# A change to a kernel

A Trainium2 kernel in raw Bass. Each change is traced through the code before it is run; then its result is given, and at the end why.

## The inputs

From the reference program:

~~~python
D_MODEL = 1024
BATCH = 1
SEQ = 256
DEPTH = 2
DEC_BATCH = 8
DEC_SEQ = 1
PAST_LEN = 256
PAGE_SIZE = 128
N_META = 16
N_EVEN = (DEPTH + 1) // 2
N_ODD = DEPTH // 2
D_SSM = D_MODEL // 2
SSM_GROUP = 16
N_SSM_GROUPS = D_SSM // SSM_GROUP
SSM_STATE = 64
N_HEADS = 8
HEAD_DIM = 64
D_ATT = N_HEADS * HEAD_DIM
N_IDX_HEADS = 8
IDX_DIM = 64
TOPK_MAX = 256
QBLOCK = 64
ROPE_THETA = 10000.0
POOL_WINDOWS = (2, 4, 8, 16)
POOL_GROUP_DIM = D_MODEL // len(POOL_WINDOWS)
POOL_HIST = max(POOL_WINDOWS) - 1
D_FF = 2816
N_EXPERTS = 8
TOP_K_EXPERTS = 2
D_FF_EXPERT = 3584
EPS = 1e-6
SPLITS = (D_SSM, D_SSM + D_ATT, D_SSM + 2 * D_ATT, D_SSM + 3 * D_ATT,
          D_SSM + 3 * D_ATT + N_IDX_HEADS * IDX_DIM,
          D_SSM + 3 * D_ATT + N_IDX_HEADS * IDX_DIM + IDX_DIM)
D_IN0 = SPLITS[-1] + N_IDX_HEADS
kernel_name = "hybrid_s5_dsa_pool_moe_step"
~~~

The reference program's inputs, by name, type and shape:

~~~text
x_prompt: float32 [1, 256, 1024]
x_sample: float32 [8, 1, 1024]
cache_k: float32 [1, 20, 128, 8, 64]
cache_v: float32 [1, 20, 128, 8, 64]
cache_kidx: float32 [1, 20, 128, 64]
page_table: int32 [8, 2]
state_ssm_re: float32 [1, 8, 32, 64]
state_ssm_im: float32 [1, 8, 32, 64]
state_pool: float32 [1, 8, 15, 1024]
meta_tokens: float32 [16, 1024]
norm_mix0: float32 [1, 1024]
w_in0: float32 [1, 1024, 2632]
q_norm: float32 [1, 64]
k_norm: float32 [1, 64]
ssm_lambda_re: float32 [1, 32, 64]
ssm_lambda_im: float32 [1, 32, 64]
ssm_log_dt: float32 [1, 32]
ssm_b_re: float32 [1, 32, 64, 16]
ssm_b_im: float32 [1, 32, 64, 16]
ssm_c_re: float32 [1, 32, 16, 64]
ssm_c_im: float32 [1, 32, 16, 64]
ssm_d: float32 [1, 512]
ssm_w_glu: float32 [1, 512, 512]
w_out0: float32 [1, 1024, 1024]
norm_ffn0: float32 [1, 1024]
ffn_w_gate: float32 [1, 1024, 2816]
ffn_w_up: float32 [1, 1024, 2816]
ffn_w_down: float32 [1, 2816, 1024]
norm_mix1: float32 [1, 1024]
pool_w: float32 [1, 4, 256, 256]
pool_scale: float32 [1, 1024]
norm_ffn1: float32 [1, 1024]
router_w: float32 [1, 1024, 8]
moe_w_gate: float32 [1, 8, 1024, 3584]
moe_w_up: float32 [1, 8, 1024, 3584]
moe_w_down: float32 [1, 8, 3584, 1024]
~~~

## The kernel

This version passes the check below. Parts that the changes do not touch are left out, as marked.

~~~python
import math
from contextlib import ExitStack
import numpy as np
import concourse.bass as bass
from concourse import mybir
F32 = mybir.dt.float32
I32 = mybir.dt.int32
U32 = mybir.dt.uint32
F32R = mybir.dt.float32r
ALU = mybir.AluOpType
ACT = mybir.ActivationFunctionType
AX = mybir.AxisListType
P = 128
D = 1024
C = D // P
NP_ = 272
NB = 8
T = NP_ + NB
TC = 3
TCN = [128, 128, 24]
QN = [128, 128, 16]
KN = [128, 256, 272]
H = 8
HD = 64
# ... lines 25 to 27 left out
FF = 2816
FT = FF // P
FE = 3584
NE = 8
FC = FE // 512
# ... lines 33 to 36 left out
SLOT = 4096
SLOTS = 3
RING = 7
# ... lines 40 to 47 left out
PARAM_COLS = [("g_mix0", C), ("g_ffn0", C), ("g_mix1", C), ("g_ffn1", C), ("pool_scale", C),
# ... lines 49 to 52 left out
    at, out = 0, {}
# ... lines 54 to 58 left out
PARAM_AT, PARAM_N = offsets(PARAM_COLS)
# ... lines 60 to 113 left out
BANKS = 7
def fill_order():
# ... lines 116 to 134 left out
        f += [("cT", b, 0), ("cT", b, 1)]
    f += ["spT", "sself", "satt"]
    f += [("wout", c) for c in range(C)] + ["norm1"]
    for i in range(FT):
# ... lines 139 to 147 stand in the diff
    return [(h, kc) for h in range(heads * i, heads * (i + 1)) for kc in range(t + 1)]
PT_FILLS = [2, 4, 1]
FILLS = fill_order()
FILL_NO = {name: n for n, name in enumerate(FILLS)}
SAMPLE_BANK = 7
def bank_of(name):
    return SAMPLE_BANK if name in ("sscore", "slogit") else FILL_NO[name] % BANKS
def bank_uses(name):
    if name in ("sscore", "slogit"):
# ... lines 157 to 169 stand in the diff
PLACES = 7
AHEAD = 5
FF_PLACES = 4
FF_AHEAD = 3
FF_BLOCKS = 2 * FT
PASS_UNITS = []
for _j in range(FC):
    PASS_UNITS += [("gate", _j), ("up", _j)] + ([("down", _j - 1)] if _j else [])
PASS_UNITS += [("down", FC - 1)]
PASS_BLOCKS = [(kind, j, q) for kind, j in PASS_UNITS for q in range(4)]
NBLK = len(PASS_BLOCKS)
# ... lines 181 to 186 stand in the diff
        def sem(name):
            if name not in sems:
                sems[name] = ctx.enter_context(nc.semaphore(name))
            return sems[name]
        def sb(name, n, dt=F32):
# ... lines 192 to 207 stand in the diff
        bank_full = [sem(f"bank{b}_full") for b in range(8)]
        bank_free = [sem(f"bank{b}_free") for b in range(8)]
        slot_full = [sem(f"slot{s}_full") for s in range(SLOTS + 1)]
        def const(name):
            at, n = CONST_AT[name]
            return consts[:, at:at + n]
        def param(name):
            at, n = PARAM_AT[name]
            return params[:, at:at + n]
        def carve(tensor, start):
            at = [start]
            def take(n):
                v = tensor[:, at[0]:at[0] + n]
                at[0] += n
                return v
            return take, at
        x3 = xT[:, :].rearrange("p (c t) -> p c t", c=C)
        h3 = hT[:, :].rearrange("p (c t) -> p c t", c=C)
        ycat = h3
        ident, ones, iota = const("ident"), const("ones"), const("iota")
# ... lines 228 to 232 left out
        tk, _ = carve(small, 0)
# ... lines 234 to 243 left out
        cur = tk(6)
        rt = [tk(24) for _ in range(8)]
        f16 = [tk(NJ) for _ in range(14)]
        tk, at = carve(low, 0)
# ... lines 248 to 263 left out
        tk, at = carve(ring, m1)
# ... lines 265 to 278 left out
        tk, at = carve(ring, m1)
# ... lines 280 to 292 left out
        tk, at = carve(low, 0)
# ... lines 294 to 296 left out
        tk, at = carve(low, FT * T + C * T + 6 * T)
        pl = tk(C * T).rearrange("p (c t) -> p c t", c=C)
        hist = tk(C * NB * 15).rearrange("p (c b r) -> p c b r", c=C, b=NB)
        assert at[0] <= M2, at
# ... lines 301 to 325 stand in the diff
        over, ranko = tk(16), tk(16)
        oh = tk(4 * 16).rearrange("p (k e) -> p k e", k=4)
        prod = tk(TC * 4 * 16).rearrange("p (t k e) -> p t k e", t=TC, k=4)
        idxf = tk(TC * 8).rearrange("p (t e) -> p t e", t=TC)
        oh1, oh2 = [tk(TC * NE).rearrange("p (t e) -> p t e", t=TC) for _ in range(2)]
# ... lines 331 to 337 stand in the diff
            eng.wait_ge(bank_full[bank_of(name)], bank_uses(name))
        def emptied(eng, name):
            eng.wait_ge(bank_free[bank_of(name)], bank_uses(name))
        def pass_filled(eng, name, i):
            b = PASS_BANK[name]
            eng.wait_ge(bank_full[b], FIRST_FILL[b] + len(PASS_FILLS[b]) * i + PASS_FILL_AT[name] + 1)
# ... lines 344 to 349 stand in the diff
            return bank_free[bank_of(name)]
        def ps(name):
            return bank[bank_of(name)]
        def view(slot, width):
# ... lines 354 to 370 left out
        def _(sp):
            def to_slot(n, dst, src):
                sp.dma_start(dst, src).then_inc(slot_full[slot_of(n)], 16)
            def load_unit(n):
# ... lines 375 to 377 left out
                elif n >= len(MIXER_UNITS):
                    sp.wait_ge(sem("mixer_over"), 1)
                w_in = a["w_in"].rearrange("(c p) n -> p c n", p=P)
                cols = {"u": 0, "q": 512, "k": 1024, "v": 1536, "qi": 2048}
# ... lines 382 to 403 left out
            for n in range(len(MIXER_UNITS)):
                load_unit(n)
                if n == 0:
                    sp.dma_start(pages[0:1, :], a["page_table"]).then_inc(sem("pages_in"), 16)
                    sp.wait_ge(sem("x_in"), 16)
# ... lines 409 to 432 left out
            for b in range(2, NB):
                sp.wait_ge(sem("values_used"), b - 1)
# ... lines 435 to 437 left out
            def expert_half(e, after, h):
                kind, j = PASS_UNITS[h // 2]
                k, s = h % 2, h % PLACES
                if kind == "down":
                    f = 4 * j + 2 * k
                    src = a["moe_down"].rearrange("e (f p) n -> p (e f) n", p=P)[:, bass.ds(e * (FE // P) + f, 2), :]
                else:
                    src = a["moe_" + kind][bass.ds(e, 1), k * 512:(k + 1) * 512, j * 512:(j + 1) * 512].rearrange(
                        "o (c p) n -> p (o c) n", p=P)
                dst = raw_w[:, s * 2 * BLOCK:(s + 1) * 2 * BLOCK].rearrange(
                    "p (c n) -> p c n", n=BLOCK if kind == "down" else 512)
                if after is not None:
                    sp.wait_ge(sem("low_ready"), after[0] + (after[1] + 2 * (h - PLACES) + 2))
                sp.dma_start(dst, src).then_inc(sem(f"raw{s}_full"), 16)
# ... lines 452 to 466 left out
            sp.wait_ge(sem("passes_ready"), 1)
            n_pass = sp.value_load(exp_i[0:1, PASSES:PASSES + 1], min_val=NE, max_val=PASSES)
            with sp.If(n_pass > NE):
                with sp.Fori(NE, n_pass) as i:
# ... lines 471 to 480 stand in the diff
            sp.wait_ge(sem("ki_out"), 16 * TC)
            sp.wait_ge(sem("state_out"), 16 * 2)
            sp.wait_ge(sem("pool_out"), 16 * 2)
            sp.wait_ge(sem("pool_old_out"), 16)
        @block.gpsimd
        def _(pool):
# ... lines 487 to 511 left out
            for t in range(TC):
                pool.dma_start(o["kidx"][t * P:t * P + TCN[t], :], z3["kid"][0:TCN[t], t, 0:HD]).then_inc(sem("ki_out"), 16)
            pool.wait_ge(sem("qk_ready"), 2)
            for t in range(TC):
                for n in ("k", "v"):
                    if n == "v":
                        emptied(pool, ("v", t))
                    pool.dma_start(o[n][t * P:t * P + TCN[t], :], z3[n][0:TCN[t], t, :]).then_inc(sem("kv_out"), 16)
# ... lines 520 to 527 left out
        def _(pe):
            mm = nc.tensor.matmul
            def open_fill(name):
                if bank_uses(name) > 1:
                    pe.wait_ge(bank_free[bank_of(name)], bank_uses(name) - 1)
                return ps(name)
# ... lines 534 to 615 left out
            for t in range(TC):
                emptied(pe, ("qiT", t))
                for h in range(H):
                    half = slice(HD * (h % 2), HD * (h % 2) + HD)
# ... lines 620 to 649 left out
            for t in range(TC):
                nq = QN[t]
                emptied(pe, ("qT", t))
                for h in range(H):
                    half = slice(HD * (h % 2), HD * (h % 2) + HD)
# ... lines 655 to 700 left out
            for b in range(NB):
                pe.wait_ge(sem(f"cv_in{b % 2}"), 32 * (b // 2 + 1))
                for c in range(4):
                    cols = slice(b * H + 2 * c, b * H + 2 * c + 2)
# ... lines 705 to 708 left out
                last.then_inc(full("satt") if b == NB - 1 else sem("values_used"), 1)
            for co in range(C):
# ... lines 711 to 724 left out
                last.then_inc(full(("wout", co)), 1)
            norm_sums(1)
            for f in range(FT):
                for k, kind in enumerate(("gate", "up")):
# ... lines 729 to 732 left out
                    for c in range(C):
                        if n == 0:
                            pe.wait_ge(sem("xs_low"), c + 1)
                        first = mm(out[:, 0:T], w[0][:, c, :], xs[:, 0, c, :], start=(c == 0), stop=False)
                        if c == 0:
                            first.then_inc(sem("ff_begun"), 1)
                        mm(out[:, 0:T], w[0][:, c, :], xs[:, 1, c, :], start=False, stop=False)
                        last = mm(out[:, 0:T], w[1][:, c, :], xs[:, 0, c, :], start=False, stop=(c == C - 1))
                    last.then_inc(full((kind, f)), 1)
            for co in range(C):
# ... lines 743 to 749 left out
                last.then_inc(full(("down", co)), 1)
            norm_sums(2)
            pe.wait_ge(sem("normed"), 3 * C)
            for i in range(2):
# ... lines 754 to 756 left out
                last.then_inc(full(("pnew", i)), 1)
            unit_there("pool")
            w = unit("pool", 256)
            for co in range(C):
# ... lines 761 to 763 left out
                for c in (2 * g, 2 * g + 1):
                    last = mm(out[:, 0:T], w[:, c, (co % 2) * P:(co % 2) * P + P], pl[:, c, :],
                              start=(c == 2 * g), stop=(c == 2 * g + 1))
# ... lines 767 to 773 stand in the diff
                        for q in range(4):
# ... lines 775 to 787 stand in the diff
                for u in range(min(t + 1, TC)):
# ... lines 789 to 797 stand in the diff
                    b = PASS_BANK[name]
                    pe.wait_ge(bank_free[b], FIRST_FILL[b] + len(PASS_FILLS[b]) * i + PASS_FILL_AT[name])
                    return bank[b]
                def pfull(name):
                    return bank_full[PASS_BANK[name]]
                def split_mm(outs, n, xs):
# ... lines 804 to 806 left out
                    for hi, lo, out, cols, start, stop in xs:
                        first = mm(out, hi, place[:, s, 0, cols], start=start, stop=False)
                        if not begun:
                            first.then_inc(sem("blocks_begun"), 1)
# ... lines 811 to 813 left out
                        if stop:
                            last.then_inc(outs, 1) if not isinstance(outs, dict) else last.then_inc(outs[cols.start], 1)
# ... lines 816 to 825 left out
                def hidden_T(j):
                    out = open_pass(("hT", j))
                    pass_emptied(pe, ("up", j), i)
# ... lines 829 to 846 stand in the diff
                    else:
                        out = open_pass((kind, j))
                    for q in range(4):
                        if kind == "down":
                            down_block(j, q)
                        else:
                            split_mm(pfull((kind, j)), PASS_BLOCK_AT[(kind, j, q)],
                                     [(xg4[:, 0, c, :], xg4[:, 1, c, :], out[:, :], slice(512 * (c % 2), 512 * (c % 2) + 512),
                                       c == 0, c == C - 1) for c in (2 * q, 2 * q + 1)])
# ... lines 856 to 876 stand in the diff
            first = PARAM_AT["h0r"][0]
            act.dma_start(params[:, 0:first], a["params"][:, 0:first]).then_inc(sem("params_in"), 16)
            act.dma_start(xT[:, :], a["x"]).then_inc(sem("x_in"), 16)
            act.dma_start(consts[:, :], a["consts"]).then_inc(sem("consts_in"), 16)
            act.dma_start(params[:, first:], a["params"][:, first:]).then_inc(sem("mats_in"), 16)
            def squares(k, ready):
                for c in range(C):
                    ready(c)
                    A(sq[:, c, :], x3[:, c, :], ACT.Square).then_inc(sem("squares"), 1)
            def root(k):
                filled(act, f"norm{k}")
                A(std, ps(f"norm{k}")[:, 0:T], ACT.Sqrt, bias=eps, scale=1.0 / D).then_inc(free(f"norm{k}"), 1)
            def copy_out(name, dst, src=None, n=512, inc=True, scale=1.0):
                ins = A(dst, ps(name)[:, 0:n] if src is None else src, ACT.Copy, scale=scale)
                if inc:
                    ins.then_inc(free(name), 1)
# ... lines 893 to 897 left out
            A(cn, cang, ACT.Sin).then_inc(sem("sincos"), 1)
# ... lines 899 to 902 left out
            for name in FILLS[FILL_NO[("qi", 0)]:FILL_NO[("qiT", 0)]]:
                if name == "kw":
# ... lines 905 to 910 left out
                    A(z3["wi"][0:24, 2, :], kw[0:24, 2, HD:HD + H], ACT.Copy, scale=H ** -0.5).then_inc(free(name), 1)
# ... lines 912 to 926 left out
            for k, ss in enumerate((qss, kss)):
                act.wait_ge(sem("qk_squares"), k + 1)
                A(ss, ss, ACT.Sqrt, bias=eps, scale=1.0 / HD).then_inc(sem("qk_roots"), 1)
# ... lines 930 to 958 left out
            for t in range(TC):
# ... lines 960 to 964 left out
                for i in range(PT_FILLS[t]):
# ... lines 966 to 969 left out
                    else:
                        src = ps(name)[:, 0:384].rearrange("p (h k q) -> p h k q", h=H, k=TC)
                        dst = pT[t].rearrange("p (h k q) -> p h k q", h=H, k=TC)
# ... lines 973 to 985 left out
            A(sprob[0:64, :], ps("slogit")[0:64, 0:SK], ACT.Exp, bias=snm[0:64, :], scale=HD ** -0.5,
              accum_out=srs[0:64, :]).then_inc(free("slogit"), 1)
# ... lines 988 to 1009 left out
            for c in range(C):
                act.wait_ge(sem("normed"), C + c + 1)
                A(xs[:, 0, c, :], h3[:, c, :], ACT.Copy).then_inc(sem("xs_high"), 1)
            for f in range(FT):
# ... lines 1014 to 1019 left out
                A(ffa[:, f % 2, :], ps(("gate", f))[:, 0:T], ACT.Silu).then_inc(free(("gate", f)), 1)
# ... lines 1021 to 1024 left out
                copy_out(("pnew", i), pnew[0:23, i * 512:(i + 1) * 512], ps(("pnew", i))[0:23, :])
            emptied(act, ("pnew", 1))
            act.dma_start(o["pool_p"], pnew[0:15, :]).then_inc(sem("pool_out"), 16)
            act.dma_start(o["pool_s"][:, 14, :], pnew[15:23, :]).then_inc(sem("pool_out"), 16)
# ... lines 1029 to 1042 stand in the diff
                def take(name, dst, src):
                    pass_filled(act, name, i)
                    A(dst, src, ACT.Copy).then_inc(bank_free[PASS_BANK[name]], 1)
                def high_part(n):
# ... lines 1047 to 1051 left out
                    A(place[:, s, 0, :], raw_w[:, at:at + BLOCK], ACT.Copy).then_inc(sem("high_ready"), 1)
                def high_copy(name, dst, src):
                    pass_filled(act, name, i)
                    A(dst, src, ACT.Copy).then_inc(sem("high_copied"), 1)
# ... lines 1056 to 1066 stand in the diff
                    if kind == "gate" and q == 3:
                        if j >= 2:
                            pass_emptied(act, ("up", j - 2), i)
# ... lines 1070 to 1083 stand in the diff
            done = [0]
            def link(ins):
                done[0] += 1
                ins.then_inc(sem("dve_step"), 1)
                dve.wait_ge(sem("dve_step"), done[0])
            def norm(k, g):
                emptied(dve, f"norm{k}")
                link(nc.vector.reciprocal(rs, std))
                for c in range(C):
                    STT(h3[:, c, :], x3[:, c, :], g[:, c:c + 1], rs, ALU.mult, ALU.mult).then_inc(sem("normed"), 1)
# ... lines 1094 to 1121 left out
            TS(cang, s2, lim, -lim, ALU.min, ALU.max).then_inc(sem("angles"), 1)
# ... lines 1123 to 1175 left out
            def rope(v, heads):
                n = TC * heads * 32
                t1, t2, t3 = [rtmp[:, k * n:(k + 1) * n].rearrange("p (t h d) -> p t h d", t=TC, h=heads) for k in range(3)]
                cs, sn_ = [w.unsqueeze(2).to_broadcast([P, TC, heads, 32]) for w in (cos3, sin3)]
# ... lines 1180 to 1218 left out
            for out, terms in ((0, ((lbr, h0r, None), (lbi, h0i, ALU.subtract), (fr_, raw[:, :, 0, :], ALU.add),
# ... lines 1220 to 1222 left out
                for n, (f, v, op) in enumerate(terms):
                    link(TT(t8[0] if n == 0 else t8[1], v, wide(f, NB), ALU.mult))
                    if n:
                        dst = hs[:, :, out, :] if n == 3 else t8[0]
# ... lines 1227 to 1253 left out
            for hh in range(2):
                half = slice(HD * hh, HD * hh + HD)
# ... lines 1256 to 1312 left out
            for hh in range(2):
                half = slice(HD * hh, HD * hh + HD)
# ... lines 1315 to 1318 left out
            for t in range(TC):
# ... lines 1320 to 1327 left out
                cols = slice(H * t, H * t + H)
# ... lines 1329 to 1340 left out
            TS(dself[0:64, :], const("m24")[0:64, :], sprob[0:64, PAST:SK], None, ALU.mult).then_inc(sem("sample_probs"), 1)
# ... lines 1342 to 1344 left out
            nc.vector.tensor_copy(ycat[HD:P, 4:8, NP_:T], sv[HD:P, :, :, 1]).then_inc(free("satt"), 1)
            def add_residual(name, c):
                filled(dve, (name, c))
                TT(x3[:, c, :], x3[:, c, :], ps((name, c))[:, 0:T], ALU.add).then_inc(free((name, c)), 1)
            def ff_low(n):
                f, k = n // 2, n % 2
                dve.wait_ge(sem("ff_high_ready"), n + 1)
                high, low_ = [place[:, n % FF_PLACES, half, :].rearrange("p (c m) -> p c m", c=C) for half in range(2)]
                TT(low_, unit(f"ffn{f // 2}", 256)[:, k * C:(k + 1) * C, (f % 2) * P:(f % 2) * P + P],
                   high.bitcast(F32), ALU.subtract).then_inc(sem("ff_low_ready"), 1)
# ... lines 1355 to 1359 left out
            for c in range(C):
                dve.wait_ge(sem("xs_high"), c + 1)
                TT(xs[:, 1, c, :], h3[:, c, :], xs[:, 0, c, :].bitcast(F32), ALU.subtract).then_inc(sem("xs_low"), 1)
            dve.wait_ge(sem("kv_out"), 16 * 2 * TC)
            for f in range(FT):
# ... lines 1365 to 1369 left out
                TT(hff[:, f, :], ffa[:, f % 2, :], ps(("up", f))[:, 0:T], ALU.mult).then_inc(free(("up", f)), 1)
# ... lines 1371 to 1385 left out
            for g, w in enumerate(WINDOWS):
                cs = slice(2 * g, 2 * g + 2)
# ... lines 1388 to 1393 left out
                STT(pl[:, cs, NP_:T], pl[:, cs, NP_:T], 1.0 / w, h3[:, cs, NP_:T], ALU.mult,
                    ALU.subtract).then_inc(sem("pooled"), 1)
            for c in range(C):
                filled(dve, ("pool", c))
# ... lines 1398 to 1403 stand in the diff
            nc.vector.tensor_copy(lgt[:, 0:2, :], rl[:, 0:2, :])
            nc.vector.tensor_copy(lgt[0:24, 2, :], rl[0:24, 2, :]).then_inc(free("router"), 1)
            emptied(dve, "router")
            iu = idx_u.rearrange("p (t e) -> p t e", t=TC)
# ... lines 1408 to 1413 left out
            TT(g12[:, 0, :], m8r[:, :, 1], m8r[:, :, 0], ALU.subtract).then_inc(sem("router_gap"), 1)
            link(nc.vector.tensor_copy(idxf, iu))
            e8 = iota[:, 0:NE].unsqueeze(1).to_broadcast([P, TC, NE])
            TT(oh1, e8, idxf[:, :, 0:1].to_broadcast([P, TC, NE]), ALU.is_equal)
            link(TT(oh2, e8, idxf[:, :, 1:2].to_broadcast([P, TC, NE]), ALU.is_equal))
# ... lines 1419 to 1424 stand in the diff
            link(TT(g12[:, 3, :], g12[:, 1, :], g12[:, 2, :], ALU.mult))
            link(TT(oh1, oh1, g12[:, 2, :].unsqueeze(2).to_broadcast([P, TC, NE]), ALU.mult))
            link(TT(oh2, oh2, g12[:, 3, :].unsqueeze(2).to_broadcast([P, TC, NE]), ALU.mult))
            link(TT(gate, oh1, oh2, ALU.add))
            filled(dve, "rank")
            rp = ps("rank")[:, 0:4 * NE].rearrange("p (t e) -> p t e", t=4)
# ... lines 1431 to 1435 left out
            nc.vector.tensor_tensor_scan(ranko, ones[:, 0:16], over, 0.0, ALU.mult, ALU.add).then_inc(free("rank"), 1)
            emptied(dve, "rank")
            for k in range(4):
                link(STT(oh[:, k, :], ranko, float(k + 1), over, ALU.is_equal, ALU.mult))
            for b in range(2):
# ... lines 1441 to 1447 stand in the diff
                link(nc.vector.tensor_reduce(dst[:, NE:PASSES, :].rearrange("p i t -> p t i"), prod, AX.X, ALU.add))
                link(nc.vector.tensor_copy(dst[:, 0:NE, :].rearrange("p e t -> p t e"), first))
            link(TT(prod[:, 0, :, :], const("ecol").unsqueeze(1).to_broadcast([P, 4, 16]), oh, ALU.mult))
            link(nc.vector.tensor_copy(pexp[:, 0:NE], iota[:, 0:NE]))
            link(nc.vector.tensor_reduce(pexp[:, NE:PASSES], prod[:, 0, :, :], AX.X, ALU.add))
# ... lines 1453 to 1490 stand in the diff
                        pass_emptied(dve, ("gate", j), i)
                        pass_filled(dve, ("up", j), i)
                        if j >= 2:
# ... lines 1494 to 1509 stand in the diff
        return v.reshape(-1, P).T
    x = np.concatenate([i["meta_tokens"], i["x_prompt"][0], i["x_sample"][:, 0]], axis=0)
    p = np.zeros((P, PARAM_N), f)
    def put(name, v):
        at, n = PARAM_AT[name]
# ... lines 1515 to 1569 left out
~~~

## The check

Each version is built for the chip and then run in the instruction-level simulator with its race detector on. The run must end, and the outputs must be finite and agree with the reference within bounds. A version can fail by a data race, a semaphore race, a deadlock, NaN or inf, wrong values, a read of memory that it has not written, or a refusal by the build. The simulator fills memory that was never written with NaN and refuses most reads of bytes that still belong to an earlier tile. The race detector takes semaphore waits and drains, with what follows from them, as order. Queue order serves between TensorE's matmuls and transposes, except in the row-tile case below; on another engine it does not order a compute instruction's write after an earlier compute instruction's read, whatever the distance. It also counts as data races, when nothing orders them, two engines on one PSUM bank and 32-partition quadrant, reads included; two matmuls from different row tiles of one tiling mode into one bank and quadrant; and two Pool instructions in which different Q7 cores both read or both write the same 16 partitions, the cores being counted from each operand's start partition. A wait on an engine's compute instruction covers its earlier compute instructions. Most reads of SBUF or PSUM bytes last written under another tensor's name are refused, padding included.

## Change 1, to the kernel above

~~~diff
--- before.py
+++ after.py
@@ -139,9 +139,8 @@
         f += [("gate", i), ("up", i)]
     f += [("down", c) for c in range(C)] + ["norm2", ("pnew", 0), ("pnew", 1)]
     f += [("pool", c) for c in range(C)] + ["norm3"]
-    f += [("h2n", t, i) for t in range(TC) for i in range(2)]
-    f += [("xn", t, i) for t in range(TC) for i in range(2)]
-    f += ["router", "rank"]
+    f += ["router"] + [("h2n", t, i) for t in range(TC) for i in range(2)]
+    f += ["rank"] + [("xn", t, i) for t in range(TC) for i in range(2)]
     return f
 def prob_blocks(t, i):
     heads = H // PT_FILLS[t]
@@ -157,13 +156,15 @@
         return 1 if name == "sscore" else 2
     return FILL_NO[name] // BANKS + 1
 PASS_FILLS = [[("gate", j) for j in range(0, FC, 2)], [("up", j) for j in range(0, FC, 2)],
-              [("gate", j) for j in range(1, FC, 2)], [("up", j) for j in range(1, FC, 2)],
-              [("gather", 1)] + [("hT", j) for j in range(FC)] + [("scatter", k) for k in (1, 3, 5)],
+              [("gate", j) for j in range(1, FC, 2)] + [("gather", 1)], [("up", j) for j in range(1, FC, 2)],
+              [("scatter", 1), ("scatter", 3), ("hT", 0), ("scatter", 5)] + [("hT", j) for j in range(1, FC)],
               [("y", 0)], [("y", 1)],
-              [("gather", 0), "pickT"] + [("scatter", k) for k in (0, 2, 4)]]
+              [("scatter", k) for k in (0, 2, 4)] + ["pickT", ("gather", 0)]]
 PASS_BANK = {name: b for b, names in enumerate(PASS_FILLS) for name in names}
 PASS_FILL_AT = {name: k for names in PASS_FILLS for k, name in enumerate(names)}
-FIRST_FILL = [sum(bank_of(n) == b for n in FILLS) for b in range(BANKS)] + [2]
+BEFORE_FILL = [sum(bank_of(n) == b for n in FILLS) for b in range(BANKS)] + [2]
+AHEAD_FILLS = {PASS_BANK[name]: 1 for name in (("gather", 0), ("gather", 1), ("y", 0), ("y", 1))}
+FIRST_FILL = [n + AHEAD_FILLS.get(b, 0) for b, n in enumerate(BEFORE_FILL)]
 PASSES_EXTRA = 4
 PASSES = NE + PASSES_EXTRA
 BLOCK = 1024
@@ -181,6 +182,9 @@
 PASS_BLOCK_AT = {b: n for n, b in enumerate(PASS_BLOCKS)}
 PASS_HALVES = NBLK // 2
 RAW_USES = PASS_HALVES // PLACES
+HIGH_ORDER = ([("y", 0), ("y", 1)] + [("hT", j) for j in range(FC - 1)] + [("gather", 0), ("gather", 1)]
+              + [("hT", FC - 1)])
+HIGH_AT = {name: k for k, name in enumerate(HIGH_ORDER)}
 def hybrid_step(nc, a, o):
     with ExitStack() as ctx:
         sems = {}
@@ -192,16 +196,21 @@
             return ctx.enter_context(nc.sbuf_tensor(name, [P, n], dt))
         consts = sb("consts", CONST_N)
         M2 = 14100
-        low = sb("low", M2)
         small = sb("small", 1300)
         small_i = sb("small_i", 64, I32)
         expo = sb("expo", NJ, I32)
         with ExitStack() as early:
-            params, xT, hT, ring = [early.enter_context(nc.sbuf_tensor(name, [P, n], F32)) for name, n in (
-                ("params", PARAM_N), ("xT", C * T), ("hT", C * T), ("ring", RING * SLOT))]
+            low, params, xT, hT, ring = [early.enter_context(nc.sbuf_tensor(name, [P, n], F32)) for name, n in (
+                ("low", M2), ("params", PARAM_N), ("xT", C * T), ("hT", C * T), ("ring", RING * SLOT))]
+        hnr = sb("hnr", 2 * TC * D, F32R)
+        pickr = sb("pickr", TC * P, F32R)
+        pickTr = sb("pickTr", TC * P, F32R)
+        LATE_N = M2 - 2 * TC * D - 2 * TC * P
+        late = sb("late", LATE_N)
         xgr = sb("xgr", 2 * C * P, F32R)
         hbr = sb("hbr", 2 * 2 * 512, F32R)
-        sb("under_hT", PARAM_N + 2 * C * T - 2 * C * P - 2 * 2 * 512)
+        ybr = sb("ybr", 2 * D, F32R)
+        sb("under_hT", PARAM_N + 2 * C * T - 2 * C * P - 2 * 2 * 512 - 2 * D)
         raw_w = sb("raw_w", PLACES * 2 * BLOCK)
         split = sb("split", PLACES * 2 * BLOCK, F32R)
         bank = [ctx.enter_context(nc.psum_tensor(f"bank{b}", [P, 512], F32)) for b in range(8)]
@@ -301,25 +310,22 @@
         ext = low[:, 2 * C * NP_:2 * C * NP_ + C * NB * 16].rearrange("p (c b r) -> p c b r", c=C, b=NB)
         pnew = low[:, FT * T + C * T + 2 * T:FT * T + C * T + 2 * T + D]
         assert 2 * C * NP_ + C * NB * 16 <= FT * T and D <= 4 * T
-        tk, at = carve(low, 0)
-        hn = tk(TC * D).rearrange("p (t d) -> p t d", t=TC)
+        hn4 = hnr[:, :].rearrange("p (r t d) -> p r t d", r=2, t=TC)
+        pick = pickr[:, :].rearrange("p (t s) -> p t s", t=TC)
+        yb3 = ybr[:, :].rearrange("p (r d) -> p r d", r=2)
+        tk, at = carve(late, 0)
         acc = tk(TC * D).rearrange("p (t d) -> p t d", t=TC)
-        assert at[0] <= FT * T
-        tk, at = carve(low, FT * T)
         xg4 = xgr[:, :].rearrange("p (h c s) -> p h c s", h=2, c=C)
         hb5 = hbr[:, :].rearrange("p (r h f s) -> p r h f s", r=2, h=2, f=4)
         place = split[:, :].rearrange("p (s h n) -> p s h n", s=PLACES, h=2)
         xs = split[:, FF_PLACES * 2 * BLOCK:FF_PLACES * 2 * BLOCK + 2 * C * T].rearrange(
             "p (h c t) -> p h c t", h=2, c=C)
         assert FF_PLACES * 2 * BLOCK + 2 * C * T <= PLACES * 2 * BLOCK
-        pick = tk(TC * P).rearrange("p (t s) -> p t s", t=TC)
-        pickT = tk(T)
         th = tk(2 * 512).rearrange("p (r k) -> p r k", r=2)
         hb = tk(2 * 512).rearrange("p (r k) -> p r k", r=2)
-        yb = tk(D)
         sel, gate, slot_v, rk = [tk(TC * NE).rearrange("p (t e) -> p t e", t=TC) for _ in range(4)]
-        pslot = tk(PASSES * TC).rearrange("p (i t) -> p i t", i=PASSES)
-        pgate = tk(PASSES * TC).rearrange("p (i t) -> p i t", i=PASSES)
+        pslot = tk((PASSES + 1) * TC).rearrange("p (i t) -> p i t", i=PASSES + 1)
+        pgate = tk((PASSES + 1) * TC).rearrange("p (i t) -> p i t", i=PASSES + 1)
         pexp = tk(PASSES)
         cand = tk(TC * 16).rearrange("p (t b e) -> p t b e", t=TC, b=2)
         gcand = tk(TC * 16).rearrange("p (t b e) -> p t b e", t=TC, b=2)
@@ -331,7 +337,7 @@
         lgt = tk(TC * NE).rearrange("p (t e) -> p t e", t=TC)
         m8r = tk(TC * 8).rearrange("p (t e) -> p t e", t=TC)
         g12 = tk(4 * TC).rearrange("p (k t) -> p k t", k=4)
-        assert at[0] <= M2, at
+        assert at[0] <= LATE_N, at
         exp_i, idx_u = small_i[:, 0:PASSES + 1], small_i[:, 16:40].bitcast(U32)
         pages = small_i[:, 48:64]
         def filled(eng, name):
@@ -344,6 +350,14 @@
         def pass_emptied(eng, name, i):
             b = PASS_BANK[name]
             eng.wait_ge(bank_free[b], FIRST_FILL[b] + len(PASS_FILLS[b]) * i + PASS_FILL_AT[name] + 1)
+        def past_filled(eng, name, i):
+            b = PASS_BANK[name]
+            assert PASS_FILL_AT[name] == len(PASS_FILLS[b]) - 1
+            eng.wait_ge(bank_full[b], FIRST_FILL[b] + len(PASS_FILLS[b]) * i)
+        def past_emptied(eng, name, i):
+            b = PASS_BANK[name]
+            assert PASS_FILL_AT[name] == len(PASS_FILLS[b]) - 1
+            eng.wait_ge(bank_free[b], FIRST_FILL[b] + len(PASS_FILLS[b]) * i)
         def full(name):
             return bank_full[bank_of(name)]
         def free(name):
@@ -471,10 +485,10 @@
                     e = sp.value_load(exp_i[0:1, bass.ds(i, 1)], min_val=0, max_val=NE - 1)
                     first_halves(e, (NBLK * i, 0))
                     other_halves(e, (NBLK * i, 0))
-            for k in (2 * TC - 2, 2 * TC - 1):
-                b = PASS_BANK[("scatter", k)]
-                sp.wait_ge(bank_free[b], len(PASS_FILLS[b]) * n_pass + (FIRST_FILL[b] - len(PASS_FILLS[b]) + PASS_FILL_AT[("scatter", k)] + 1))
-            for t in range(TC):
+            for t in range(TC):
+                for half in range(2):
+                    b = PASS_BANK[("scatter", 2 * t + half)]
+                    sp.wait_ge(bank_free[b], len(PASS_FILLS[b]) * n_pass + (FIRST_FILL[b] + t + 1))
                 sp.dma_start(o["y"][t * P:t * P + TCN[t], :], acc[0:TCN[t], t, :]).then_inc(sem("out"), 16)
             sp.wait_ge(sem("out"), 16 * TC)
             sp.wait_ge(sem("kv_out"), 16 * 2 * TC)
@@ -767,7 +781,14 @@
                 last.then_inc(full(("pool", co)), 1)
             norm_sums(3)
             pe.wait_ge(sem("normed"), 4 * C)
-            for kind, src in (("h2n", h3), ("xn", x3)):
+            rw = param("router").rearrange("p (c e) -> p c e", c=C)
+            out = open_fill("router")
+            for t in range(TC):
+                for c in range(C):
+                    last = mm(out[0:TCN[t], t * NE:(t + 1) * NE], h3[:, c, t * P:t * P + TCN[t]], rw[:, c, :],
+                              start=(c == 0), stop=(c == C - 1))
+            last.then_inc(full("router"), 1)
+            def token_rows(kind, src):
                 for t in range(TC):
                     for i in range(2):
                         out = open_fill((kind, t, i))
@@ -775,13 +796,7 @@
                             last = nc.tensor.transpose(out[0:TCN[t], q * P:(q + 1) * P],
                                                        src[:, 4 * i + q, t * P:t * P + TCN[t]], ident)
                         last.then_inc(full((kind, t, i)), 1)
-            rw = param("router").rearrange("p (c e) -> p c e", c=C)
-            out = open_fill("router")
-            for t in range(TC):
-                for c in range(C):
-                    last = mm(out[0:TCN[t], t * NE:(t + 1) * NE], h3[:, c, t * P:t * P + TCN[t]], rw[:, c, :],
-                              start=(c == 0), stop=(c == C - 1))
-            last.then_inc(full("router"), 1)
+            token_rows("h2n", h3)
             out = open_fill("rank")
             pe.wait_ge(sem("picked"), 1)
             for t in range(TC + 1):
@@ -789,9 +804,35 @@
                     last = mm(out[:, t * NE:(t + 1) * NE], const("tri") if u == t else ones, sel[:, u, :],
                               start=(u == 0), stop=(u == min(t, TC - 1)))
             last.then_inc(full("rank"), 1)
+            token_rows("xn", x3)
+            def gather_half(half, out):
+                for q in range(4):
+                    cols = slice((4 * half + q) * P, (4 * half + q + 1) * P)
+                    for t in range(TC):
+                        for part in range(2):
+                            last = mm(out[:, q * P:(q + 1) * P], hn4[:, part, t, cols], pick[:, t, :],
+                                      start=(t == 0 and part == 0), stop=(t == TC - 1 and part == 1))
+                last.then_inc(bank_full[PASS_BANK[("gather", half)]], 1)
+            def scatter_half(k, out):
+                t, half = k // 2, k % 2
+                for part in range(2):
+                    last = mm(out[:, :], pickTr[:, t * P:(t + 1) * P], yb3[:, part, half * 512:(half + 1) * 512],
+                              start=(part == 0), stop=(part == 1))
+                last.then_inc(bank_full[PASS_BANK[("scatter", k)]], 1)
+            for t in range(TC):
+                for i in range(2):
+                    emptied(pe, ("h2n", t, i))
+            pe.wait_ge(sem("pick_ready"), 1)
+            for half in range(2):
+                b = PASS_BANK[("gather", half)]
+                pe.wait_ge(bank_free[b], BEFORE_FILL[b])
+                gather_half(half, bank[b])
+            pe.wait_ge(sem("late_zeros"), 1)
+            for half in range(2):
+                b = PASS_BANK[("y", half)]
+                pe.wait_ge(bank_free[b], BEFORE_FILL[b])
+                mm(bank[b][:, :], yb3[:, 0, 0:P], yb3[:, 0, 0:512], start=True, stop=True).then_inc(bank_full[b], 1)
             pe.wait_ge(sem("passes_ready"), 1)
-            for i in range(2):
-                emptied(pe, ("xn", 2, i))
             n_pass = pe.value_load(exp_i[0:1, PASSES:PASSES + 1], min_val=NE, max_val=PASSES)
             with pe.Fori(0, n_pass) as i:
                 def open_pass(name):
@@ -829,18 +870,12 @@
                     for f in range(4):
                         last = nc.tensor.transpose(out[:, f * P:(f + 1) * P], hb[:, j % 2, f * P:(f + 1) * P], ident)
                     last.then_inc(pfull(("hT", j)), 1)
+                def scatter_pair(t):
+                    for half in range(2):
+                        past_emptied(pe, ("y", half), i)
+                        scatter_half(2 * t + half, open_pass(("scatter", 2 * t + half)))
                 for half in range(2):
-                    out = open_pass(("gather", half))
-                    if half == 0:
-                        pe.wait_ge(sem("pick_ready"), i + 1)
-                    for q in range(4):
-                        for t in range(TC):
-                            n = TCN[t]
-                            last = mm(out[:, q * P:(q + 1) * P], hn[0:n, t, (4 * half + q) * P:(4 * half + q + 1) * P],
-                                      pick[0:n, t, :], start=(t == 0), stop=(t == TC - 1))
-                    last.then_inc(pfull(("gather", half)), 1)
-                for half in range(2):
-                    pass_emptied(pe, ("gather", half), i)
+                    past_emptied(pe, ("gather", half), i)
                 for kind, j in PASS_UNITS:
                     if kind == "down":
                         pass_emptied(pe, ("hT", j), i)
@@ -856,21 +891,28 @@
                         if (kind, j, q) == ("down", FC - 2, 1):
                             hidden_T(FC - 1)
                     if kind == "gate" and j == 0:
+                        scatter_pair(0)
+                    elif kind == "gate":
+                        hidden_T(j - 1)
+                    elif (kind, j) == ("up", 0):
+                        scatter_pair(1)
+                    elif (kind, j) == ("up", 1):
+                        scatter_pair(2)
+                    elif (kind, j) == ("down", 0):
                         out = open_pass("pickT")
                         for t in range(TC):
-                            last = nc.tensor.transpose(out[:, t * P:t * P + TCN[t]], pick[0:TCN[t], t, :],
-                                                       ident[0:TCN[t], 0:TCN[t]])
+                            last = nc.tensor.transpose(out[:, t * P:(t + 1) * P], pick[:, t, :].bitcast(F32), ident)
                         last.then_inc(pfull("pickT"), 1)
-                    elif kind == "gate":
-                        hidden_T(j - 1)
-                pass_emptied(pe, "pickT", i)
-                for half in range(2):
-                    pass_emptied(pe, ("y", half), i)
-                for k in range(2 * TC):
-                    t, half = k // 2, k % 2
-                    out = open_pass(("scatter", k))
-                    mm(out[0:TCN[t], :], pickT[:, t * P:t * P + TCN[t]], yb[:, half * 512:(half + 1) * 512],
-                       start=True, stop=True).then_inc(pfull(("scatter", k)), 1)
+                    elif (kind, j) == ("up", FC - 1):
+                        pe.wait_ge(sem("pick_ready"), i + 2)
+                        for half in range(2):
+                            gather_half(half, open_pass(("gather", half)))
+            for half in range(2):
+                past_emptied(pe, ("y", half), n_pass)
+            for k in range(2 * TC):
+                b = PASS_BANK[("scatter", k)]
+                pe.wait_ge(bank_free[b], FIRST_FILL[b] + len(PASS_FILLS[b]) * n_pass + k // 2)
+                scatter_half(k, bank[b])
         @block.scalar
         def _(act):
             A = nc.scalar.activation
@@ -1029,14 +1071,24 @@
             squares(3, lambda c: emptied(act, ("pool", c)))
             root(3)
             act.wait_ge(sem("pool_out"), 32)
-            for kind, dst in (("h2n", hn), ("xn", acc)):
-                for t in range(TC):
-                    for i in range(2):
-                        filled(act, (kind, t, i))
-                        n = TCN[t]
-                        copy_out((kind, t, i), dst[0:n, t, i * 512:(i + 1) * 512], ps((kind, t, i))[0:n, :])
+            act.wait_ge(sem("hn_zeroed"), 1)
+            for t in range(TC):
+                for i in range(2):
+                    filled(act, ("h2n", t, i))
+                    n = TCN[t]
+                    A(hn4[0:n, 0, t, i * 512:(i + 1) * 512], ps(("h2n", t, i))[0:n, :], ACT.Copy).then_inc(sem("hn_high"), 1)
             act.wait_ge(sem("router_gap"), 1)
             A(g12[:, 1, :], g12[:, 0, :], ACT.Exp).then_inc(sem("router_exp"), 1)
+            for t in range(TC):
+                for i in range(2):
+                    filled(act, ("xn", t, i))
+                    n = TCN[t]
+                    copy_out(("xn", t, i), acc[0:n, t, i * 512:(i + 1) * 512], ps(("xn", t, i))[0:n, :])
+            for half in range(2):
+                b = PASS_BANK[("gather", half)]
+                act.wait_ge(bank_full[b], BEFORE_FILL[b] + 1)
+                A(xg4[:, 0, 4 * half:4 * half + 4, :], bank[b][:, :].rearrange("p (c s) -> p c s", c=4),
+                  ACT.Copy).then_inc(sem("high_copied"), 1)
             act.wait_ge(sem("passes_ready"), 1)
             n_pass = act.value_load(exp_i[0:1, PASSES:PASSES + 1], min_val=NE, max_val=PASSES)
             with act.Fori(0, n_pass) as i:
@@ -1056,11 +1108,14 @@
                 def hidden_high(j):
                     high_copy(("hT", j), hb5[:, j % 2, 0, :, :],
                               bank[PASS_BANK[("hT", 0)]][:, :].rearrange("p (f s) -> p f s", f=4))
+                def y_high(half):
+                    A(yb3[:, 0, half * 512:(half + 1) * 512], bank[PASS_BANK[("y", half)]][:, :],
+                      ACT.Copy).then_inc(sem("high_copied"), 1)
                 for n in range(AHEAD):
                     high_part(n)
                 for half in range(2):
-                    high_copy(("gather", half), xg4[:, 0, 4 * half:4 * half + 4, :],
-                              bank[PASS_BANK[("gather", half)]][:, :].rearrange("p (c s) -> p c s", c=4))
+                    past_filled(act, ("y", half), i)
+                    y_high(half)
                 for n, (kind, j, q) in enumerate(PASS_BLOCKS):
                     if n + AHEAD < NBLK:
                         high_part(n + AHEAD)
@@ -1070,14 +1125,20 @@
                         pass_filled(act, ("gate", j), i)
                         b = PASS_BANK[("gate", j)]
                         A(th[:, j % 2, :], bank[b][:, :], ACT.Silu).then_inc(bank_free[b], 1)
-                        if j == 0:
-                            take("pickT", pickT, bank[PASS_BANK["pickT"]][:, 0:T])
-                        else:
+                        if j > 0:
                             hidden_high(j - 1)
+                    if (kind, j, q) == ("down", 0, 3):
+                        take("pickT", pickTr[:, :], bank[PASS_BANK["pickT"]][:, 0:TC * P])
+                    if (kind, j, q) == ("down", FC - 2, 0):
+                        for half in range(2):
+                            high_copy(("gather", half), xg4[:, 0, 4 * half:4 * half + 4, :],
+                                      bank[PASS_BANK[("gather", half)]][:, :].rearrange("p (c s) -> p c s", c=4))
                     if (kind, j, q) == ("down", FC - 2, 2):
                         hidden_high(FC - 1)
-                for half in range(2):
-                    take(("y", half), yb[:, half * 512:(half + 1) * 512], bank[PASS_BANK[("y", half)]][:, :])
+            for half in range(2):
+                past_filled(act, ("y", half), n_pass)
+                A(yb3[:, 0, half * 512:(half + 1) * 512], bank[PASS_BANK[("y", half)]][:, :],
+                  ACT.Copy).then_inc(sem("high_copied"), 1)
         @block.vector
         def _(dve):
             TT, TS, STT = nc.vector.tensor_tensor, nc.vector.tensor_scalar, nc.vector.scalar_tensor_tensor
@@ -1398,6 +1459,7 @@
                 STT(x3[:, c, :], ps(("pool", c))[:, 0:T], param("pool_scale")[:, c:c + 1], x3[:, c, :], ALU.mult,
                     ALU.add).then_inc(free(("pool", c)), 1)
             norm(3, param("g_ffn1"))
+            nc.vector.memset(hn4[:, :, 2, :].bitcast(F32), 0.0).then_inc(sem("hn_zeroed"), 1)
             link(nc.vector.memset(lgt, 0.0))
             filled(dve, "router")
             rl = ps("router")[:, 0:TC * NE].rearrange("p (t e) -> p t e", t=TC)
@@ -1419,6 +1481,13 @@
             link(TT(sel, oh1, oh2, ALU.add))
             TT(sel, sel, const("valid")[:, 0:TC].unsqueeze(2).to_broadcast([P, TC, NE]), ALU.mult).then_inc(sem("picked"), 1)
             dve.wait_ge(sem("picked"), 1)
+            dve.wait_ge(sem("hn_zeroed"), 1)
+            for t in range(TC):
+                for i in range(2):
+                    n, cols = TCN[t], slice(i * 512, (i + 1) * 512)
+                    dve.wait_ge(sem("hn_high"), 2 * t + i + 1)
+                    TT(hn4[0:n, 1, t, cols], ps(("h2n", t, i))[0:n, :], hn4[0:n, 0, t, cols].bitcast(F32),
+                       ALU.subtract).then_inc(free(("h2n", t, i)), 1)
             dve.wait_ge(sem("router_exp"), 1)
             link(TS(g12[:, 2, :], g12[:, 1, :], 1.0, None, ALU.add))
             link(nc.vector.reciprocal(g12[:, 2, :], g12[:, 2, :]))
@@ -1441,7 +1510,9 @@
                 link(TS(cand[:, :, b, :], slot_v, -128.0 * (b + 1), None, ALU.add))
                 link(nc.vector.tensor_copy(gcand[:, :, b, :], gate))
             ohb = oh.unsqueeze(1).to_broadcast([P, TC, 4, 16])
-            for dst, src, first in ((pslot, cand, slot_v), (pgate, gcand, gate)):
+            nc.vector.memset(pgate[:, 0:1, :], 0.0)
+            nc.vector.memset(pslot[:, PASSES:PASSES + 1, :], -1.0)
+            for dst, src, first in ((pslot[:, 0:PASSES, :], cand, slot_v), (pgate[:, 1:PASSES + 1, :], gcand, gate)):
                 for t in range(TC):
                     sv_ = src[:, t, :, :].rearrange("p b e -> p (b e)").unsqueeze(1).to_broadcast([P, 4, 16])
                     link(TT(prod[:, t, :, :], sv_, oh, ALU.mult))
@@ -1453,38 +1524,64 @@
             link(nc.vector.tensor_copy(exp_i[:, 0:PASSES], pexp))
             link(TS(over[:, 0:1], ranko[:, 15:16], float(NE), None, ALU.add))
             nc.vector.tensor_copy(exp_i[:, PASSES:PASSES + 1], over[:, 0:1]).then_inc(sem("passes_ready"), 1)
+            dve.wait_ge(sem("passes_ready"), 1)
+            for t in range(TC):
+                last = TS(pick[:, t, :], iota, pslot[:, 0, t:t + 1], None, ALU.is_equal)
+            last.then_inc(sem("pick_ready"), 1)
             for i in range(2):
                 emptied(dve, ("xn", 2, i))
-            dve.wait_ge(sem("passes_ready"), 1)
+            nc.vector.memset(pickTr[:, :].bitcast(F32), 0.0)
+            nc.vector.memset(ybr[:, :].bitcast(F32), 0.0).then_inc(sem("late_zeros"), 1)
+            for half in range(2):
+                cs = slice(4 * half, 4 * half + 4)
+                dve.wait_ge(sem("high_copied"), half + 1)
+                TT(xg4[:, 1, cs, :], bank[PASS_BANK[("gather", half)]][:, :].rearrange("p (c s) -> p c s", c=4),
+                   xg4[:, 0, cs, :].bitcast(F32), ALU.subtract).then_inc(bank_free[PASS_BANK[("gather", half)]], 1)
+            def add_scattered(k):
+                t, half = k // 2, k % 2
+                n, b = TCN[t], PASS_BANK[("scatter", k)]
+                dst = acc[0:n, t, half * 512:(half + 1) * 512]
+                STT(dst, bank[b][0:n, :], cur[0:n, TC + t:TC + t + 1], dst, ALU.mult, ALU.add).then_inc(bank_free[b], 1)
             n_pass = dve.value_load(exp_i[0:1, PASSES:PASSES + 1], min_val=NE, max_val=PASSES)
             with dve.Fori(0, n_pass) as i:
-                nc.vector.tensor_copy(cur[:, 0:TC].unsqueeze(1), pslot[:, bass.ds(i, 1), :])
-                nc.vector.tensor_copy(cur[:, TC:2 * TC].unsqueeze(1), pgate[:, bass.ds(i, 1), :]).then_inc(sem("pass_cols"), 1)
-                dve.wait_ge(sem("pass_cols"), i + 1)
-                for t in range(TC):
-                    last = TS(pick[:, t, :], iota, cur[:, t:t + 1], None, ALU.is_equal)
-                last.then_inc(sem("pick_ready"), 1)
                 def low_part(n):
                     s, h = n % PLACES, n // 2
                     at = (h % PLACES) * 2 * BLOCK + (n % 2) * BLOCK
                     dve.wait_ge(sem("high_ready"), NBLK * i + n + 1)
                     TT(place[:, s, 1, :], raw_w[:, at:at + BLOCK], place[:, s, 0, :].bitcast(F32),
                        ALU.subtract).then_inc(sem("low_ready"), 1)
-                def low_copy(k, name, dst, src, high):
-                    dve.wait_ge(sem("high_copied"), (FC + 2) * i + k + 1)
+                def low_copy(name, dst, src, high):
+                    dve.wait_ge(sem("high_copied"), len(HIGH_ORDER) * i + (2 + HIGH_AT[name] + 1))
                     TT(dst, src, high.bitcast(F32), ALU.subtract).then_inc(bank_free[PASS_BANK[name]], 1)
                 def hidden_low(j):
-                    low_copy(2 + j, ("hT", j), hb5[:, j % 2, 1, :, :],
+                    low_copy(("hT", j), hb5[:, j % 2, 1, :, :],
                              bank[PASS_BANK[("hT", 0)]][:, :].rearrange("p (f s) -> p f s", f=4), hb5[:, j % 2, 0, :, :])
+                def add_pair(t):
+                    for half in range(2):
+                        pass_filled(dve, ("scatter", 2 * t + half), i)
+                        add_scattered(2 * t + half)
                 for n in range(AHEAD):
                     low_part(n)
                 for half in range(2):
-                    cs = slice(4 * half, 4 * half + 4)
-                    low_copy(half, ("gather", half), xg4[:, 1, cs, :],
-                             bank[PASS_BANK[("gather", half)]][:, :].rearrange("p (c s) -> p c s", c=4), xg4[:, 0, cs, :])
+                    cols = slice(half * 512, (half + 1) * 512)
+                    low_copy(("y", half), yb3[:, 1, cols], bank[PASS_BANK[("y", half)]][:, :], yb3[:, 0, cols])
+                nc.vector.tensor_copy(cur[:, 0:TC].unsqueeze(1), pslot[:, bass.ds(i + 1, 1), :])
+                nc.vector.tensor_copy(cur[:, TC:2 * TC].unsqueeze(1), pgate[:, bass.ds(i, 1), :]).then_inc(sem("pass_cols"), 1)
+                dve.wait_ge(sem("pass_cols"), i + 1)
                 for n, (kind, j, q) in enumerate(PASS_BLOCKS):
                     if n + AHEAD < NBLK:
                         low_part(n + AHEAD)
+                    if (kind, j, q) == ("up", 0, 0):
+                        add_pair(0)
+                    if (kind, j, q) == ("gate", 1, 0):
+                        add_pair(1)
+                    if (kind, j, q) == ("down", 0, 0):
+                        add_pair(2)
+                    if (kind, j, q) == ("gate", 3, 0):
+                        pass_filled(dve, "pickT", i)
+                        for t in range(TC):
+                            last = TS(pick[:, t, :], iota, cur[:, t:t + 1], None, ALU.is_equal)
+                        last.then_inc(sem("pick_ready"), 1)
                     if kind == "gate" and q == 3 and j > 0:
                         hidden_low(j - 1)
                     if kind == "up" and q == 3:
@@ -1494,16 +1591,26 @@
                             pass_filled(dve, ("hT", j - 2), i)
                         b = PASS_BANK[("up", j)]
                         TT(hb[:, j % 2, :], th[:, j % 2, :], bank[b][:, :], ALU.mult).then_inc(bank_free[b], 1)
+                    if (kind, j, q) == ("down", FC - 2, 0):
+                        for half in range(2):
+                            cs = slice(4 * half, 4 * half + 4)
+                            low_copy(("gather", half), xg4[:, 1, cs, :],
+                                     bank[PASS_BANK[("gather", half)]][:, :].rearrange("p (c s) -> p c s", c=4), xg4[:, 0, cs, :])
                     if (kind, j, q) == ("down", FC - 2, 2):
                         hidden_low(FC - 1)
-                for k in range(2 * TC):
-                    t, half = k // 2, k % 2
-                    n, b = TCN[t], PASS_BANK[("scatter", k)]
-                    pass_filled(dve, ("scatter", k), i)
-                    dst = acc[0:n, t, half * 512:(half + 1) * 512]
-                    STT(dst, bank[b][0:n, :], cur[0:n, TC + t:TC + t + 1], dst, ALU.mult, ALU.add).then_inc(bank_free[b], 1)
                 for k in (2 * TC - 2, 2 * TC - 1):
                     pass_emptied(dve, ("scatter", k), i)
+            for half in range(2):
+                cols = slice(half * 512, (half + 1) * 512)
+                dve.wait_ge(sem("high_copied"), len(HIGH_ORDER) * n_pass + (2 + half + 1))
+                TT(yb3[:, 1, cols], bank[PASS_BANK[("y", half)]][:, :], yb3[:, 0, cols].bitcast(F32),
+                   ALU.subtract).then_inc(bank_free[PASS_BANK[("y", half)]], 1)
+            nc.vector.tensor_copy(cur[:, TC:2 * TC].unsqueeze(1), pgate[:, bass.ds(n_pass, 1), :]).then_inc(sem("pass_cols"), 1)
+            dve.wait_ge(sem("pass_cols"), n_pass + 1)
+            for k in range(2 * TC):
+                b = PASS_BANK[("scatter", k)]
+                dve.wait_ge(bank_full[b], FIRST_FILL[b] + len(PASS_FILLS[b]) * n_pass + k // 2 + 1)
+                add_scattered(k)
 def pack_inputs(i):
     f = np.float32
     def per_channel(v):
~~~

### Trace

1. Hunks in order.
- `fill_order`: router moves ahead of h2n, and rank goes between h2n and xn.
- Pass fills: gather 1 goes to bank 2, the odd scatters move ahead of hT 1 in bank 4, and bank 7 ends in pickT, gather 0. `BEFORE_FILL` and +1 for banks 2, 5, 6, 7 are new.
- `HIGH_ORDER` numbers the ACT copies.
- SBUF: `low` becomes early; `hnr`, `pickr`, `pickTr`, `late`, `ybr` are new. Views move, and `pslot`/`pgate` get 13 rows.
- Helpers `past_filled`, `past_emptied` are new. SP stores y one t at a time.
- PE: router first, gather and zero y fills before the loop, scatters one pass late, and a tail.
- ACT and DVE: matching copies, splits, memsets, shifted `pgate`, tail.

2. Space. `hnr` 6144 + `pickr` 384 + `pickTr` 384 + `late` 7188 = 14100 = M2, so the addresses above stay. `under_hT` loses the 2048 that `ybr` takes. PARAM_N is not printed, so that remainder cannot be formed. In `late`: acc 3072, th and hb 2048, four tables 96, pslot and pgate 78, pexp 12, cand and gcand 96, over/ranko 32, oh 64, prod 192, idxf 24, oh1/oh2 48, lgt/m8r/g12 60. This is 5822 from the printed sizes, below 7188.

3. Does a late tensor overwrite live old bytes? acc sits at 6912..9984 and `pnew` at 8960..9984; ACT waits `pool_out` 32 before the xn copies. The router tables start at 12032, over the tail of `pl` (10080..12320) and `hist` (12320..13280). PE reads of pl end before the DVE wait on the pool fills; DVE reads of hist come before `pooled`, which feeds those fills. Whether the DMA behind `pool_old_out` reads hist is not printed. `hn4` memsets hit 2048..3072 and 5120..6144, old hff, win_a, win_b and ext, whose readers end before norm3. `xgr` and `ybr` cover params, xT and later bytes. ACT writes xgr after a gather fill, which PE issues after every router matmul and transpose; DVE clears ybr after `emptied(dve, ("xn", 2, i))`. Both are ordered.

4. Fill numbers with norm3 = N: router N+1, h2n N+2..N+7, rank N+8, xn N+9..N+14. rank reuses router's bank, freed before `picked`. xn reuses the h2n banks and norm3's, each freed by the DVE subtraction. Could the engines cross here? ACT copies h2n before it waits on `router_gap`; DVE gives `router_gap`, then `picked`, then waits `hn_high`; PE issues h2n before waiting `picked`. There is no cycle.

5. Padding of t=2: the gather now uses all 128 rows. `memset(hn4[:, :, 2, :])` clears both parts, and both writers of rows 0:24 wait for `hn_zeroed`. Pick rows there are comparisons of finite slots, since lgt is zeroed. Zero times 0 or 1 adds nothing, and acc uses only rows 0:24.

6. Counts before the loop. Bank 7 has BEFORE 2; the early gather makes 3 = FIRST. Bank 2 likewise. The y banks get a zero fill after `late_zeros`. `high_copied` is 2. In pass 0 `past_emptied` gather wants FIRST, given by the two DVE splits. y split asks 11*0+3 and 4; ACT's y copies supply these.

7. A pass: FC=7, NBLK=84, units gate0, up0, gate1, up1, down0, gate2, ... up6, down5, down6. PE fills bank 4 as scatter1 (after gate0), scatter3 (up0), hT0 (gate1), scatter5 (up1), hT1..hT6: the list exactly. Bank 7: scatter0, 2, 4, pickT (down0), gather0 (after up6). Bank 2: gate1, 3, 5, gather1. ACT copies run y0, y1, hT0..hT5, gather0, gather1 at block 76, hT6 at 78: 11, equal to HIGH_ORDER.

8. Deadlock? DVE block 4 waits scatter0/1, which PE issues after blocks 0..3; low parts through 9 exist. Block 8 waits scatter2/3 after blocks 4..7. hT0 needs scatter3 freed, done at block 8. Block 16 waits scatter5, which needs hT0 freed at DVE block 11. ACT waits pickT at block 19 with high parts through 24 made, and PE needs only 19. Middle trip i=5: PE wants `pick_ready` 7 after up6; the initial 1 plus six passes gives 7, the last from DVE block 32. All proceed.

9. Meaning of the shift. Pass i transposes pick i at down0; DVE changes pick at gate3 only after pickT is filled, then PE gathers i+1. The next pass scatters with pickTr i and gate `pgate[i+1]`, stored from row 1. Pass 0 multiplies zeros by gate 0 and memset data. The tail reads `pgate[n_pass]`, at most row 12 of 13. The extra last gather may use slots of an unused pass, but no matmul consumes it.

10. Reuse. pickTr: ACT waits pickT filled, after PE's scatter reads; PE sees the write through bank 7 free before gather0. yb3: ACT waits the y fill, which PE finishes after its scatters. xg4: the gather fill follows all gate and up matmuls. cur: scatter reads are covered by `pass_emptied` for scatter 4 and 5. Its pick read is covered through `pick_ready`, PE gather, ACT `high_copied`, and the DVE wait. th, hb in the next pass: y fill implies hT6, which implies up6 emptied. acc across passes is ordered by the same end waits.

11. Two engines on a bank: h2n, gather, y and hT are each read by ACT then by DVE after `hn_high` or `high_copied`. PE refills only on DVE's free. The Trainium skill names concurrent reads of one bank and quadrant by two engines as a collision; none overlap here.

12. ACT used to end a pass waiting for y; now it starts `high_part(0..4)` of the next pass before that wait. Places 0..4 were last read by blocks 77..81. Does `high_part` wait on `blocks_begun` across passes? Those lines are left out, so it is an open risk, not a finding.

13. Operands: both gather and scatter inputs are F32R; the transpose bitcasts pick to F32 with an F32 ident; memsets bitcast to F32. Widths 128 and 512 fit one bank. Whether the builder objects to F32R bytes zeroed as F32, the Trainium skill does not say.

14. Tail: scatter k waits free FIRST+len*n_pass+k//2; first met by gather0 or hT6 freed. SP waits +t+1 on banks 7 and 4 before storing acc t. The counts match.

15. No printed line gives a fault. The riskiest new access is `pick` rewritten by DVE in mid-pass, closed by `pass_filled(dve, "pickT", i)`. Remaining doubt is in the unseen `high_part` wait and the F32R memsets. The forecast is a pass.

Verdict before the run: it passes the check (chance of passing: 75 in 100).

### Result

The version failed with a data race.

~~~text
RaceCondition: Single-core race (core 0)
WRITE(ybr) without proper synchronization with prior op READ(ybr) which is PE instruction #2171, but this WRITE is only synchronized with PE instructions through #2170.
Prior Instruction I-4487 :  PE Matmult wait:S[bank6_free]>=36 out=[dt.float32@bank6_set:[[512, 128], [1, 512]]] in=[dt.float32r@ybr_set:[[2048, 128], [1, 512]], dt.float32r@ybr_set:[[2048, 128], [1, 128]]] start_tensor_calc=True stop_tensor_calc=True tile_size=(128, 128) tile_position=(0, 0)  update:S[bank6_full]++1
Current Instruction I-6149 : ACT Activation wait:S[bank5_full]>=R[Activation_tmp_6146] out=[dt.float32r@ybr_set:[[2048, 128], [1, 512]]] in=[dt.float32@bank5_set:[[512, 128], [1, 512]], 0, 1, 0] func=ActivationFunctionType.Copy  update:S[high_copied]++1
~~~

## Trying a fix

The prior instruction, I-4487, is PE's zero matmul for `("y", 1)`: it waits for bank6_free at 36, fills bank6 and reads `yb3[:, 0, 0:P]` and `yb3[:, 0, 0:512]`. The current instruction, I-6149, is ACT's `y_high(0)`, which writes those first 512 columns but waits only for bank5_full. The added line before the loop uses columns 0:512 for both halves, and bank5's fill is issued before bank6's, so its count covers PE only through #2170, not #2171. Each read must be complete when its own bank is filled. Reading each half's own columns supplies that: ACT rewrites 512:1024 only after the bank6 fill. A wait for both fills would also serve, but would add order in ACT. In the loop and the tail, scatter reads precede both y fills or follow both y emptyings.

~~~diff
--- before.py
+++ after.py
@@ -832,5 +832,6 @@
                 b = PASS_BANK[("y", half)]
                 pe.wait_ge(bank_free[b], BEFORE_FILL[b])
-                mm(bank[b][:, :], yb3[:, 0, 0:P], yb3[:, 0, 0:512], start=True, stop=True).then_inc(bank_full[b], 1)
+                mm(bank[b][:, :], yb3[:, 0, half * 512:half * 512 + P], yb3[:, 0, half * 512:(half + 1) * 512],
+                   start=True, stop=True).then_inc(bank_full[b], 1)
             pe.wait_ge(sem("passes_ready"), 1)
             n_pass = pe.value_load(exp_i[0:1, PASSES:PASSES + 1], min_val=NE, max_val=PASSES)
~~~

The bank5 fill now covers the only zero matmul that reads columns 0:512, and the bank6 fill covers the reader of 512:1024. `late_zeros` still covers both ranges, so both products stay zero. No count or space total changes. The remaining risk lies behind this first loop fault: the left-out wait in `high_part` across passes, and the shifted gather and scatter steps. Their printed counts agree, so a pass is the likelier result. Chance of passing: 77 in 100.

The patched version passed the check.

The run confirms the new columns: the check passes with each zero matmul reading the half that ACT rewrites after that matmul's own bank is full. The patched version was not run on a chip. The patch cures the fault with no added wait; the zero fills, their counts and the early start of the next pass's high parts are kept. The printed code shows no other place to mend; the wait in `high_part` stands in left-out lines, and only the run speaks for it.

## Why change 1 failed

The rule is the checker's: a write on ACT needs a semaphore path from every earlier read of the same bytes on PE. A count on one bank gives such a path only from the matmuls issued up to that fill.

Before the change no matmul read `yb` ahead of the loop. Its readers were the scatters at the end of a pass, and PE finished them before the next y fills for which ACT waited.

A chip would not get other values (not run). `memset(ybr[:, :].bitcast(F32), 0.0)` makes the bank 5 product zero, so ACT writes zeros over zeros and the bank 6 matmul reads zeros either way.

The trace in hindsight. The forecast before the change was wrong. Step 10 closed the reuse of `yb3` with "ACT waits the y fill, which PE finishes after its scatters". That speaks of one fill and of scatters from a previous pass. It holds from pass 1 on, when the y fills are `down` products that do not read `yb3`. It was not tested for pass 0, where the y fills are themselves the readers.

Step 6 counted the two zero fills and their semaphores but never wrote down their operands. Setting the columns that each fill reads beside the columns that `y_high(half)` writes, and the bank that it waits for, would have shown the missing order.

Step 15's "No printed line gives a fault" is false, since the placeholder matmul and the `y_high` loop are both printed. It then ranked the rewrite of `pick` as the riskiest access, although that one has a wait. The unit, block and fill counts in steps 7 and 8 recount correctly. The patched version leaves them as they were.

To carry over. When dummy fills are added to prime a software-pipelined loop, list what each one reads, and check that before the first pass overwrites an operand its waits cover every fill that reads those bytes (a wait for the last of them on one engine covers the earlier ones), or give each fill only the bytes that its own bank's wait protects.
